# A change to a kernel

A Trainium2 kernel in raw Bass. Each change is traced through the code before it is run; then its result is given, and at the end why.

## The inputs

From the reference program:

~~~python
D_MODEL = 1024
BATCH = 1
SEQ = 512
DEPTH = 2
DEC_BATCH = 8
DEC_SEQ = 1
PAST_LEN = 256
PAGE_SIZE = 128
N_A = DEPTH // 2
N_B = DEPTH - N_A
HEAD_DIM = 64
N_HEADS = D_MODEL // (2 * HEAD_DIM)
QK_DIM = N_HEADS * 2 * HEAD_DIM
V_DIM = N_HEADS * 2 * HEAD_DIM
D_FF = ((8 * D_MODEL // 3 + 255) // 256) * 256
CONV_WIDTH = 31
ROPE_THETA = 10000.0
Q_BLOCK = 128
EPS = 1e-6
LAMBDA_STD = 0.1
kernel_name = "yoco_conformer_diffattn_step"
_drawn_inputs = setup_inputs
def setup_inputs(seed: int = 0) -> dict:
    key = jax.random.key(seed)
    ks = jax.random.split(key, 32)
    n_pages = PAST_LEN // PAGE_SIZE
    n_pool = (DEC_BATCH * n_pages * 5) // 4
    f32 = jnp.float32
    nrm = lambda k, shape, s: jax.random.normal(k, shape, f32) * s
    gain = lambda k, shape: 1.0 + 0.02 * jax.random.normal(k, shape, f32)
    page_table = jax.random.permutation(ks[5], n_pool)[:DEC_BATCH * n_pages]
    page_table = page_table.reshape(DEC_BATCH, n_pages).astype(jnp.int32)
    return {
        "x_prompt": nrm(ks[0], (BATCH, SEQ, D_MODEL), 1.0),
        "x_sample": nrm(ks[1], (DEC_BATCH, DEC_SEQ, D_MODEL), 1.0),
        "state_conv": nrm(ks[2], (N_A, DEC_BATCH, CONV_WIDTH - 1, D_MODEL), 0.5),
        "cache_k": nrm(ks[3], (n_pool, PAGE_SIZE, N_HEADS, 2 * HEAD_DIM), 1.0),
        "cache_v": nrm(ks[4], (n_pool, PAGE_SIZE, N_HEADS, 2 * HEAD_DIM), 1.0),
        "page_table": page_table,
        "norm_ffn": gain(ks[6], (DEPTH, 2, D_MODEL)),
        "ffn_w_in": nrm(ks[7], (DEPTH, 2, D_MODEL, 2 * D_FF), D_MODEL ** -0.5),
        "ffn_w_out": nrm(ks[8], (DEPTH, 2, D_FF, D_MODEL), D_FF ** -0.5),
        "norm_mix": gain(ks[9], (DEPTH, D_MODEL)),
        "conv_w_in": nrm(ks[10], (N_A, D_MODEL, 2 * D_MODEL), D_MODEL ** -0.5),
        "conv_b_in": nrm(ks[11], (N_A, 2 * D_MODEL), 0.02),
        "conv_dw": nrm(ks[12], (N_A, CONV_WIDTH, D_MODEL), CONV_WIDTH ** -0.5),
        "conv_dw_b": nrm(ks[13], (N_A, D_MODEL), 0.02),
        "conv_ln_g": gain(ks[14], (N_A, D_MODEL)),
        "conv_ln_b": nrm(ks[15], (N_A, D_MODEL), 0.02),
        "conv_w_out": nrm(ks[16], (N_A, D_MODEL, D_MODEL), D_MODEL ** -0.5),
        "conv_b_out": nrm(ks[17], (N_A, D_MODEL), 0.02),
        "kv_norm": gain(ks[18], (D_MODEL,)),
        "w_kv": nrm(ks[19], (D_MODEL, QK_DIM + V_DIM), D_MODEL ** -0.5),
        "w_q": nrm(ks[20], (N_B, D_MODEL, QK_DIM), D_MODEL ** -0.5),
        "lambda_q1": nrm(ks[21], (N_B, HEAD_DIM), LAMBDA_STD),
        "lambda_k1": nrm(ks[22], (N_B, HEAD_DIM), LAMBDA_STD),
        "lambda_q2": nrm(ks[23], (N_B, HEAD_DIM), LAMBDA_STD),
        "lambda_k2": nrm(ks[24], (N_B, HEAD_DIM), LAMBDA_STD),
        "subln_g": gain(ks[25], (N_B, 2 * HEAD_DIM)),
        "w_o": nrm(ks[26], (N_B, V_DIM, D_MODEL), V_DIM ** -0.5),
        "norm_final": gain(ks[27], (D_MODEL,)),
    }
def setup_inputs(seed=0):
    import zlib
    import numpy as np
    out = dict(_drawn_inputs(seed))
    spreads = {}
    factors = {'norm_ffn': 3.76,
     'norm_mix': 2.667,
     'conv_b_in': 2.754,
     'conv_ln_g': 3.259,
     'conv_ln_b': 2.867,
     'kv_norm': 2.906,
     'lambda_q1': 4.077,
     'lambda_k1': 6.874,
     'subln_g': 41.346,
     'norm_final': 9.702,
     'conv_b_out': 5.392}
    for name, (base, spread) in spreads.items():
        noise = np.random.default_rng([zlib.crc32(name.encode()), seed]).standard_normal(out[name].shape)
        drawn = base * np.exp(spread * noise) if base else spread * noise
        out[name] = __import__('jax').numpy.asarray(drawn.astype(out[name].dtype))
    for name, factor in factors.items():
        out[name] = (out[name] * factor).astype(out[name].dtype)
    return out
~~~

## The kernel

This version passes the check below. Parts that the changes do not touch are left out, as marked.

~~~python
import math
from contextlib import ExitStack
import numpy as np
import concourse.bass as bass
from concourse import mybir
from concourse.alu_op_type import AluOpType as ALU
F32 = mybir.dt.float32
F32R = mybir.dt.float32r
BF16 = mybir.dt.bfloat16
I32 = mybir.dt.int32
ACT = mybir.ActivationFunctionType
AX = mybir.AxisListType
P = 128
D = 1024
KD = D // P
SEQ = 512
NS = 8
T = SEQ + NS
HALF = T // 2
FF = 2816
KF = FF // P
HEADS = 8
HD = 64
CW = 31
PAST = 256
PAGE = 128
NPG = PAST // PAGE
# ... lines 28 to 33 left out
NEG = -1.0e30
VEC = {}
# ... lines 36 to 41 left out
C_ID, C_ROT, C_MASK, C_PAIR, C_EVEN, C_ODD = 0, P, 2 * P, 3 * P, 3 * P + HD, 3 * P + HD + 1
NCST = C_ODD + 1
# ... lines 44 to 46 left out
    def __init__(self, kind, tiles, chunks, per, weights, j=0):
        self.kind, self.tiles, self.chunks, self.per, self.weights, self.j = kind, tiles, chunks, per, weights, j
# ... lines 49 to 81 left out
def trunk(nc, xT, vec_d, cst_d, rope_d, lam_d, stateT, state, cache_k, cache_v, pages, w_in, w_out, c_in, c_out,
# ... lines 83 to 89 left out
    with ExitStack() as ctx:
        def sb(name, shape, dt=F32):
            return ctx.enter_context(nc.sbuf_tensor(name, shape, dt))
        def sem(name):
            return ctx.enter_context(nc.semaphore(name))
        cursor = [-(-nc.sbuf_base // 32) * 32]
        top = cursor[0]
        def place(name, shape, dt=F32, at=None):
            size = int(np.prod(shape[1:])) * (2 if dt == BF16 else 4)
            if at is None:
                at = cursor[0]
                cursor[0] += -(-size // 32) * 32
            where[name] = (at, at + -(-size // 32) * 32)
            return nc.alloc_sbuf_tensor_at(name, shape, dt, offset=at)
        where = {}
# ... lines 105 to 113 left out
        acc = place("acc", [P, T])
        sq = place("sq", [P, 2, T])
# ... lines 116 to 119 left out
        cst = place("cst", [P, NCST])
# ... lines 121 to 123 left out
        v_s = place("v_s", [P, HEADS, NS])
        neglam = place("neglam", [P, 1])
        pairco = place("pairco", [P, 1])
# ... lines 127 to 133 left out
        mx_s = place("mx_s", [P, 4])
# ... lines 135 to 143 left out
        XG, HH, HL = where["xg_hi"][0], where["h_hi"][0], where["h_lo"][0]
        room = MIX * T * 4
        def over(base, size, items):
            made, at = [], base
            for name, shape in items:
                made.append(place(name, shape, at=at))
                at = where[name][1]
            assert at <= base + size, (items, at - base - size)
            return made
# ... lines 153 to 157 left out
        past, = over(HH + (KF - STATE_TILES) * T * 4, STATE_TILES * T * 4, [("past", [P, KD, CW - 1, NS])])
        weighed, = over(where["sq"][0], 2 * T * 4, [("weighed", [P, CW - 1, NS])])
        k_new, = over(HL, room, [("k_new", [P, KD, T])])
        cs_k, v_tok = over(HH, room, [("cs_k", [P, 2, T]), ("v_tok", [P, KD, SEQ])])
        qT, cs_q, pr = over(HL, room, [("qT", [P, KD, T]), ("cs_q", [P, 2, T]), ("pr", [P, 2, 2, SEQ])])
        kT, at_n, aT, s_dec, p_dec, an_dec = over(HH, room, [
            ("kT", [P, KD, T]), ("at_n", [P, 2, SEQ]), ("aT", [P, 2, SEQ]), ("s_dec", [P, NPG, NS, 2 * HEADS]),
            ("p_dec", [P, PAST + 1]), ("an_dec", [P, NS, HEADS])])
        vT, page = over(XG, 2 * KD * T * 4, [("vT", [P, SEQ // P, D]), ("page", [P, 4, D])])
# ... lines 167 to 177 stand in the diff
        ps_rot = ps_all[:, 6:8, 0:HALF]
        def halves(ap):
            return ap.rearrange("p (a b) -> p a b", a=2)
        raw_full = [sem(f"raw_full{s}") for s in range(4)]
# ... lines 182 to 221 left out
        ln_scaled = sem("ln_scaled")
        ln_done = sem("ln_done")
        dve_self = sem("dve_self")
# ... lines 225 to 232 stand in the diff
        scores_done = sem("scores_done")
        max_done = sem("max_done")
        exp_done = sem("exp_done")
        a_done = sem("a_done")
        aT_done = sem("aT_done")
        aT_copied = sem("aT_copied")
# ... lines 239 to 241 left out
        o_lo_made = sem("o_lo_made")
        kprod_done = sem("kprod_done")
        kred_done = sem("kred_done")
        d_new, d_scores, d_max, d_exp, d_weights = (sem(n) for n in ("d_new", "d_scores", "d_max", "d_exp", "d_weights"))
        d_turned, d_turned_read, d_out, d_squared, d_stat, d_normed = (
            sem(n) for n in ("d_turned", "d_turned_read", "d_out", "d_squared", "d_stat", "d_normed"))
        d_inv, d_spread = sem("d_inv"), sem("d_spread")
        d_cleared, d_av_copied, d_av_turned = sem("d_cleared"), sem("d_av_copied"), sem("d_av_turned")
# ... lines 250 to 259 left out
        def groups(engine, ph, body, first=False, last=False):
# ... lines 261 to 282 left out
        def col(name, i):
            at = VEC[name] + i
            return vec[:, at:at + 1] if isinstance(at, int) else vec[:, bass.ds(at, 1)]
        def at(tensor, m):
# ... lines 287 to 294 left out
        MID_DVE = 10
        EARLY = 5
        Q0 = KIND["q"][0].unit0
# ... lines 298 to 309 stand in the diff
        def _(sp):
            def load_chunk(ph, g, c):
                n = ph.chunk0 + 4 * g + c
                if not (isinstance(n, int) and n < 4):
                    wait_then_address(sp, weights_ready, n - 3)
                dst = raw[:, c, 0:ph.tiles * P].rearrange("p (k c) -> p k c", c=P)
                sp.dma_start(dst, ph.weights(g, c)).then_inc(raw_full[c], 16)
            def page_of(i, cache):
                pg = sp.value_load(pages_s[0:1, i:i + 1], min_val=0, max_val=NPOOL - 1)
                return cache[bass.ds(pg, 1), :, :].rearrange("a t f -> (a t) f")
            def load_page(i):
                if i >= len(K_SLOTS):
                    sp.wait_ge(kprod_done, i - len(K_SLOTS) + 1)
                s = i % len(K_SLOTS)
                sp.dma_start(K_SLOTS[s], page_of(i, cache_k)).then_inc(k_page_full[s], 16)
            def load_q(b):
                if b >= 2:
# ... lines 327 to 338 stand in the diff
            for i in range(len(x_in)):
                k = slice(i * KD // len(x_in), (i + 1) * KD // len(x_in))
                sp.dma_start(x[:, k, :], xT[:, k, :]).then_inc(x_in[i], 16)
            load_chunk(first_chunk, 0, 1)
            sp.dma_start(cst[:, :], cst_d).then_inc(inputs, 16)
            sp.dma_start(lam_row[0:1, :, :], lam_d).then_inc(inputs, 16)
            sp.dma_start(pages_s[0:1, :], pages).then_inc(inputs, 16)
            load_chunk(first_chunk, 0, 2)
            load_chunk(first_chunk, 0, 3)
            sp.dma_start(past[:, :, :, :], stateT).then_inc(in_state, 16)
            for ph in phases:
                if ph.kind == "o":
                    for c in range(4):
                        load_chunk(ph, 0, c)
                    sp.wait_ge(chunk_used, ph.chunk0)
                    sp.wait_ge(rope_done, 2 * KD)
                    for i in range(NS * NPG):
                        load_page(i)
                        if i == 1:
# ... lines 358 to 364 stand in the diff
                elif ph.kind == "conv_in":
                    for g in range(ph.groups):
                        for c in range(4):
                            load_chunk(ph, g, c)
                else:
                    groups(sp, ph, lambda g: [load_chunk(ph, g, c) for c in range(4)
                                              if not (ph is first_chunk and isinstance(g, int))], first=ph is first_chunk)
            sp.wait_ge(kv_out, N_KV_OUT)
            sp.wait_ge(out_done, N_OUT)
        @block.tensor
        def _(pe):
            def chunk(ph, g, c, between=(), tiles=None, halves=(0, 1)):
# ... lines 377 to 379 left out
                slot = c % 2 if ph.per == 1 else c // 2
# ... lines 381 to 384 left out
                for k in tiles or range(ph.tiles):
# ... lines 386 to 398 left out
                    for i, (w, m) in enumerate(((w_hi, hi), (w_hi, lo), (w_lo, hi))):
                        for s in halves:
                            mm = nc.tensor.matmul(unit[slot][:, s, :], w[:, c % 2, k * P:(k + 1) * P],
                                                  m[:, s * HALF:(s + 1) * HALF], start=kk == 0 and i == 0,
                                                  stop=kk == ph.per * ph.tiles - 1 and i == 2)
                if halves[-1] == 1:
                    mm.then_inc(chunk_used, 1)
            def mean(m, src, out):
                for s in range(2):
                    mm = nc.tensor.matmul(out[:, s, :], ones_d[:, :], src[:, s * HALF:(s + 1) * HALF],
                                          start=m == 0, stop=m == KD - 1)
                return mm
            def tap_products(m):
# ... lines 412 to 415 left out
                for i in range(n):
                    if i % PE_TAPS == 0:
                        pe.wait_ge(diag_made, PE_TAPS * m + min(i + PE_TAPS, n))
                    mm = nc.tensor.matmul(ps_all[:, 4 + m % 2, :], diagonal(m, i), glu[:, m % 2, v + i:v + i + SEQ],
                                          start=i == 0, stop=i == n - 1)
                mm.then_inc(pe_tapped, 1)
# ... lines 422 to 424 left out
            def layer_norm(made):
                tap_products(KD - 1)
                for m in range(KD - 3, KD):
                    mm = conv_mean(m)
                mm.then_inc(mean_done, 1)
                pe.wait_ge(rstd_made, made)
                for m in range(KD):
                    pe.wait_ge(squared, 2 * KD + m + 1)
                    mm = mean(m, sq[:, m % 2, :], ps_stat)
                    if m < KD - 1:
                        mm.then_inc(sq_used, 1)
                mm.then_inc(var_done, 1)
            def variance(sums, free):
# ... lines 438 to 442 left out
                for s in range(2):
                    mm = nc.tensor.matmul(ps_stat[:, s, :], ones_d[:, :], acc[:, s * HALF:(s + 1) * HALF], start=True, stop=True)
                mm.then_inc(var_done, 1)
            def turn_v(m):
# ... lines 447 to 451 left out
                for t in range(SEQ // P):
                    mm = nc.tensor.transpose(ps_all[:, 6, t * P:(t + 1) * P], t_gate[:, m % 2, t * P:(t + 1) * P],
                                             cst[:, C_ID:C_ID + P])
                mm.then_inc(v_turned, 1)
            def scores(s):
                h, t = divmod(s, SEQ // P)
                keys = (t + 1) * P
                if s >= 2:
                    pe.wait_ge(exp_done, s - 1)
                for c in range(2):
                    rows = slice(c * HD, (c + 1) * HD)
                    nc.tensor.matmul(ps_all[:, 2 * (s % 2) + c, 0:keys], qT[rows, h, t * P:(t + 1) * P],
                                     kT[rows, h, 0:keys], start=True, stop=False)
                for c in range(2):
                    mm = nc.tensor.matmul(ps_all[:, 2 * (s % 2) + c, keys - P:keys], ident_b[:, :], mask_b[:, :],
                                          start=False, stop=True)
# ... lines 468 to 477 stand in the diff
                h, t = divmod(s, SEQ // P)
                pe.wait_ge(aT_copied, s + 1)
                if s:
                    pe.wait_ge(o_taken, s)
                for k in range(t + 1):
                    mm = nc.tensor.matmul(ps_all[:, 6, t * P:(t + 1) * P], aT[:, s % 2, k * P:(k + 1) * P],
                                          vT[:, k, h * P:(h + 1) * P], start=k == 0, stop=k == t)
                mm.then_inc(o_done, 1)
            def turn_o(h):
                pe.wait_ge(o_normed, h + 1)
                if h:
                    pe.wait_ge(o_lo_made, h)
                for t in range(SEQ // P):
                    mm = nc.tensor.transpose(ps_all[:, 7, t * P:(t + 1) * P], o_raw[h % 2][:, t, :], cst[:, C_ID:C_ID + P])
                mm.then_inc(o_turned, 1)
            def turn_q():
                for h in range(HEADS):
# ... lines 495 to 527 stand in the diff
                turn_q()
                pe.wait_ge(drained, Q0 + KD)
                pe.wait_ge(in_kt, 16)
                pe.wait_ge(mask_made, 2)
# ... lines 532 to 534 left out
                for s in range(STEPS + 4):
                    if s + 2 < STEPS:
                        scores(s + 2)
                    if s < STEPS:
                        turn_a(s)
                    if 1 <= s <= STEPS:
                        if s == 1:
                            pe.wait_ge(in_vt, 16)
# ... lines 543 to 564 stand in the diff
                                 ).then_inc(d_stat, 1)
                o = KIND["o"][0]
                chunk(o, 0, 0, tiles=range(KD // 2), halves=(0,))
                pe.wait_ge(d_inv, 2)
                nc.tensor.matmul(ps_all[:, 4, 0:HD], inv[0:HD, 0:1].broadcast_to([HD, P]), cst[0:HD, C_ID:C_ID + HD],
                                 start=True, stop=True).then_inc(d_spread, 1)
                chunk(o, 0, 0, tiles=range(KD // 2, KD), halves=(0,))
                chunk(o, 0, 1, halves=(0,))
# ... lines 573 to 616 left out
        def _(act):
            def round_hi(ph, g, c):
# ... lines 619 to 623 left out
                nc.scalar.activation(w_hi[:, c % 2, 0:w], raw[:, c, 0:w], ACT.Copy).then_inc(hi_made, 1)
# ... lines 625 to 695 left out
            def conv_in(ph):
# ... lines 697 to 734 left out
                for m in range(KD):
                    act.wait_ge(ln_scaled, m + 1)
                    nc.scalar.activation(t_act[:, m % 2, :], t_gate[:, m % 2, :], ACT.Silu, scale=col("ln_g", m),
                                         bias=col("ln_b", m)).then_inc(ln_done, 1)
                    act.wait_ge(ln_done, m + 1)
                    nc.scalar.activation(h_hi[:, MIX + m, :], t_act[:, m % 2, :], ACT.Copy).then_inc(h_hi_made, 1)
            def swap(r, u):
                act.wait_ge(drained, u + 1)
                for b in range(4):
                    to, of = b * (HD // 2), (b ^ 1) * (HD // 2)
                    act.dma_start(t_out[to:to + HD // 2, r % 2, :], t_gate[of:of + HD // 2, r % 2, :]).then_inc(swapped[r % 2], 16)
# ... lines 746 to 759 left out
            def store_v(m):
                act.wait_ge(v_turned, m + 1)
                nc.scalar.activation(v_tok[:, m, :], ps_all[:, 6, :], ACT.Copy).then_inc(v_copied, 1)
# ... lines 763 to 765 left out
            def v(ph):
# ... lines 767 to 776 left out
                act.dma_start(vs_d, v_s[:, :, :]).then_inc(kv_out, 16)
            def attention():
                def exps(s):
                    keys = (s % 4 + 1) * P
# ... lines 781 to 783 left out
                    for c in range(2):
                        e = nc.scalar.activation(pr[:, s % 2, c, 0:keys], ps_all[:, 2 * (s % 2) + c, 0:keys], ACT.Exp,
                                                 bias=nmx[:, s % 2, c:c + 1],
                                                 accum_out=lsum[:, s // 4 % 2, s % 4, c:c + 1])
                    e.then_inc(exp_done, 1)
                act.wait_ge(q_turned, 1)
                nc.scalar.activation(kprod[0:NS, :].rearrange("p (a c) -> p a c", a=2), ps_all[0:NS, 4:6, :], ACT.Copy
# ... lines 791 to 794 left out
                for s in range(STEPS + 5):
                    if s + 1 < STEPS:
                        exps(s + 1)
# ... lines 798 to 809 stand in the diff
                        o_t = ps_all[:, 6, t * P:(t + 1) * P]
                        nc.scalar.activation(junk[:, :], o_t, ACT.Square, accum_out=ssq[:, h % 2, t:t + 1])
                        nc.scalar.activation(o_raw[h % 2][:, t, :], o_t, ACT.Copy).then_inc(o_taken, 1)
                    h, t = divmod(s - 8, 4)
                    if t == 0 and 0 <= h < HEADS:
# ... lines 815 to 823 stand in the diff
                                     ACT.Copy, scale=sub_g[:, 0:1]).then_inc(o_hi_made, 1)
            for ph in phases:
                if fresh(ph) and ph is not phases[0]:
# ... lines 827 to 844 left out
        def _(dve):
            links = [0]
            def link(instruction):
                links[0] += 1
                instruction.then_inc(dve_self, 1)
                dve.wait_ge(dve_self, links[0])
# ... lines 851 to 857 left out
            def ahead(ph, g, c):
                to = coming(ph, g, c)
# ... lines 860 to 865 left out
            def rms():
                step = 2 * made[0]
# ... lines 868 to 871 left out
                dve.wait_ge(newton, step + 1)
                nc.vector.scalar_tensor_tensor(acc[:, :], acc[:, :], -0.5, rstd[:, :], ALU.mult, ALU.mult).then_inc(newton, 1)
                dve.wait_ge(newton, step + 2)
                nc.vector.scalar_tensor_tensor(rstd[:, :], acc[:, :], 1.5, rstd[:, :], ALU.add, ALU.mult).then_inc(rstd_made, 1)
# ... lines 876 to 883 left out
            for m in range(1, KD):
# ... lines 885 to 887 left out
                nc.vector.tensor_tensor(acc[:, :], acc[:, :], sq[:, m % 2, :], ALU.add).then_inc(summed, 2 if m == 1 else 1)
# ... lines 889 to 982 left out
            def conv_in(ph):
# ... lines 984 to 1022 left out
                for m in range(KD):
                    nc.vector.tensor_tensor(t_gate[:, m % 2, :], conv[:, m, :], rstd[:, :], ALU.mult).then_inc(ln_scaled, 1)
# ... lines 1025 to 1027 left out
            def rotary(ph):
                r0 = 0 if ph.kind == "k" else KD
                cs = cs_k if ph.kind == "k" else cs_q
                def sine(r):
                    dve.wait_ge(swapped[r % 2], 64 * (r // 2 + 1))
                    nc.vector.tensor_tensor(t_out[:, r % 2, :], t_out[:, r % 2, :], cs[:, 1, :], ALU.mult).then_inc(sin_done, 1)
                for g in range(ph.groups):
                    for c in range(4):
# ... lines 1036 to 1039 left out
                        if ph.kind == "q":
                            nc.vector.scalar_tensor_tensor(halves(t_gate[:, r % 2, :]), unit[c % 2], SCALE, halves(rstd[:, :]),
                                                           ALU.mult, ALU.mult).then_inc(drained, 1)
# ... lines 1043 to 1066 left out
            def attention():
                def maxima(s):
                    keys = (s % 4 + 1) * P
                    dve.wait_ge(scores_done, s + 1)
                    nc.vector.tensor_reduce(nmx[:, s % 2, :], ps_all[:, 2 * (s % 2):2 * (s % 2) + 2, 0:keys], AX.X, ALU.max,
                                            negate=True).then_inc(max_done, 1)
                def combine(s):
                    e, keys = s % 2, (s % 4 + 1) * P
                    dve.wait_ge(exp_done, s + 1)
                    both = lsum[:, s // 4 % 2, s % 4, :]
                    link(nc.vector.reciprocal(coef[:, e:e + 1], both[:, 1:2]))
                    link(nc.vector.scalar_tensor_tensor(coef[:, e:e + 1], coef[:, e:e + 1], neglam[:, 0:1], both[:, 0:1], ALU.mult, ALU.mult))
                    if s >= 2:
                        dve.wait_ge(aT_done, s - 1)
# ... lines 1081 to 1109 stand in the diff
                    if s < STEPS:
                        combine(s)
                    if s + 2 < STEPS:
                        maxima(s + 2)
                    h, t = divmod(s - 5, 4)
                    if t == 0 and 0 <= h < HEADS:
                        l0 = lsum[:, h % 2, :, 0]
                        link(nc.vector.scalar_tensor_tensor(var[:, 0:SEQ // P], l0, EPS, l0, ALU.mult, ALU.mult))
                        dve.wait_ge(o_taken, SEQ // P * (h + 1))
                        nc.vector.scalar_tensor_tensor(var[:, 0:SEQ // P], ssq[:, h % 2, :], 1.0 / P, var[:, 0:SEQ // P],
                                                       ALU.mult, ALU.add).then_inc(o_var, 1)
                    h, t = divmod(s - 8, 4)
                    if t == 0 and 0 <= h < HEADS:
# ... lines 1123 to 1136 stand in the diff
                        dve.wait_ge(k_page_full[i % len(K_SLOTS)], 16 * (i // len(K_SLOTS) + 1))
                        if g == 0:
                            dve.wait_ge(qb_full[b % 2], 16 * (b // 2 + 1))
                        nc.vector.tensor_tensor(kprod[:, :], K_SLOTS[i % len(K_SLOTS)], qb[:, b % 2, :], ALU.mult
                                                ).then_inc(kprod_done, 1)
                        dve.wait_ge(kprod_done, i + 1)
# ... lines 1143 to 1151 stand in the diff
                dve.wait_ge(d_spread, 1)
                nc.vector.tensor_tensor(dec_n[:, :], ps_all[:, 4, 0:HD], dec_o[:, :], ALU.mult).then_inc(d_normed, 1)
                dve.wait_ge(o_hi_made, HEADS + 1)
                nc.vector.scalar_tensor_tensor(h_lo[:, MIX:KF, SEQ:T], dec_n[:, :].rearrange("p (h b) -> p h b", h=HEADS),
                                               sub_g[:, 0:1], h_hi[:, MIX:KF, SEQ:T], ALU.mult, ALU.subtract).then_inc(o_lo_made, 1)
# ... lines 1157 to 1178 left out
        def _(pool):
            nc.gpsimd.memset(ones_d[:, :], 1.0 / D).then_inc(const_done, 1)
# ... lines 1181 to 1198 left out
            def up(ph):
                def body(g):
                    for q in range(2):
                        p = ph.pair0 + 2 * g + q
                        pool.wait_ge(act_done, p + 1)
                        nc.gpsimd.tensor_tensor(t_gate[:, q, :], t_act[:, q, :], rstd[:, :], ALU.mult).then_inc(act_scaled, 1)
# ... lines 1205 to 1217 left out
            def rotary(ph):
                r0, u0 = (0, K0) if ph.kind == "k" else (KD, Q0)
                cs, out = (cs_k, k_new) if ph.kind == "k" else (cs_q, qT)
                def both(r):
                    pool.wait_ge(sin_done, r + 1)
                    pool.wait_ge(cos_done, r + 1)
                    nc.gpsimd.tensor_tensor(out[:, r - r0, :], t_act[:, r % 2, :], t_out[:, r % 2, :], ALU.add
                                            ).then_inc(rope_done, 1)
                pool.wait_ge(in_rope[ph.kind == "q"], 16)
                for r in range(r0, r0 + KD):
                    pool.wait_ge(drained, u0 + r - r0 + 1)
                    nc.gpsimd.tensor_tensor(t_act[:, r % 2, :], t_gate[:, r % 2, :], cs[:, 0, :], ALU.mult).then_inc(cos_done, 1)
                    if r > r0:
                        both(r - 1)
# ... lines 1232 to 1237 stand in the diff
                    power(SEQ // P).then_inc(o_inv, 1)
                    pool.wait_ge(o_inv, h + 1)
                    nc.gpsimd.tensor_tensor(o_raw[h % 2], o_raw[h % 2], inv[:, 0:SEQ // P].unsqueeze(2).broadcast_to([P, SEQ // P, P]),
# ... lines 1241 to 1248 stand in the diff
                power(1, HD).then_inc(d_inv, 1)
            def power(n, rows=P):
                return nc.gpsimd.tensor_tensor(inv[0:rows, 0:n], var[0:rows, 0:n], minus_half[0:rows, 0:n], ALU.pow)
            for ph in phases:
# ... lines 1253 to 1261 left out
                elif ph.kind == "v":
                    for m in range(KD):
                        pool.wait_ge(drained, V0 + m + 1)
                        nc.gpsimd.tensor_copy(v_s[:, m, :], t_gate[:, m % 2, SEQ:T]).then_inc(vs_copied, 1)
                else:
                    add_squares()
def kernel(**inputs):
# ... lines 1269 to 1274 left out
    rows = np.concatenate([a[n].reshape(-1, P) for n in (
# ... lines 1276 to 1279 left out
    cst = np.concatenate([np.eye(P, dtype=f32), rot, np.where(i[None, :] > i[:, None], NEG, 0.0).astype(f32),
# ... lines 1281 to 1310 left out
    y, k, v_s, tail = tokens(r["y"]), tokens(r["k_new_out"]), tokens(r["v_new_s"]), tokens(r["conv_tail"])
# ... lines 1312 to 1316 left out
~~~

## The check

Each version is built for the chip and then run in the instruction-level simulator with its race detector on. The run must end, and the outputs must be finite and agree with the reference within bounds. A version can fail by a data race, a semaphore race, a deadlock, NaN or inf, wrong values, a read of memory that it has not written, or a refusal by the build. The simulator fills memory that was never written with NaN and refuses most reads of bytes that still belong to an earlier tile. The race detector takes semaphore waits and drains, with what follows from them, as order. Queue order serves between TensorE's matmuls and transposes, except in the row-tile case below; on another engine it does not order a compute instruction's write after an earlier compute instruction's read, whatever the distance. It also counts as data races, when nothing orders them, two engines on one PSUM bank and 32-partition quadrant, reads included; two matmuls from different row tiles of one tiling mode into one bank and quadrant; and two Pool instructions in which different Q7 cores both read or both write the same 16 partitions, the cores being counted from each operand's start partition. A wait on an engine's compute instruction covers its earlier compute instructions. Most reads of SBUF or PSUM bytes last written under another tensor's name are refused, padding included.

## Change 1, to the kernel above

~~~diff
--- before.py
+++ after.py
@@ -167,11 +167,13 @@
         page_4, = over(where["cs_q"][0], 2 * T * 4, [("page_4", [P, D])])
         tg0 = where["t_gate"][0]
         qb, kprod = over(tg0, 6 * T * 4, [("qb", [P, 2, D]), ("kprod", [P, D])])
-        av, = over(XG, SEQ // P * D * 4, [("av", [P, D])])
-        at_dec, own, dec_o, dec_sq, dec_n, fold, z_dec = over(tg0 + D * 4, 2 * D * 4, [("at_dec", [P, NPG, NS, HD + HEADS])] + [
-            (n, [P, HD]) for n in ("own", "dec_o", "dec_sq", "dec_n", "fold")] + [("z_dec", [P, NS, HEADS, 2])])
-        K_SLOTS = [page[:, i, :] for i in range(4)] + [page_4[:, :]]
-        V_SLOTS = K_SLOTS + [qb[:, 0, :]]
+        av, = over(XG, SEQ // P * D * 4, [("av", [P, SEQ])])
+        own, dec_o, dec_sq, dec_n, z_dec = over(where["sq"][0], T * 4, [
+            (n, [P, HD]) for n in ("own", "dec_o", "dec_sq", "dec_n")] + [("z_dec", [P, NS, HEADS, 2])])
+        at_dec = [place("at_dec0", [P, NS * HD], at=where["acc"][0]), place("at_dec1", [P, NS * HD], at=where["sq"][0] + T * 4)]
+        K_SLOTS = [page[:, i, :] for i in range(3)]
+        V_ALL = K_SLOTS + [page[:, 3, :], page_4[:, :]]
+        BATCH = NS // 2
         ps_all = ctx.enter_context(nc.psum_tensor("ps_all", [P, 8, 512], F32))
         unit = [ps_all[:, 2 * s:2 * s + 2, 0:HALF] for s in range(2)]
         ps_stat = ps_all[:, 4:6, 0:HALF]
@@ -225,8 +227,8 @@
         in_kt, in_vt = sem("in_kt"), sem("in_vt")
         vec_in = sem("vec_in")
         x_in = [sem(f"x_in{i}") for i in range(4)]
-        k_page_full = [sem(f"k_page_full{s}") for s in range(5)]
-        v_page_full = [sem(f"v_page_full{s}") for s in range(6)]
+        k_page_full = [sem(f"k_page_full{s}") for s in range(3)]
+        v_page_full = [sem(f"v_page_full{i}") for i in range(NS * NPG)]
         q_turned, q_copied, q_stored = sem("q_turned"), sem("q_copied"), sem("q_stored")
         qb_full = [sem(f"qb_full{s}") for s in range(2)]
         v_page_used = sem("v_page_used")
@@ -298,12 +300,21 @@
         K0 = KIND["k"][0].unit0
         V0 = KIND["v"][0].unit0
         STEPS = HEADS * (SEQ // P)
-        SCORES_AT = NS * NPG + 8
-        TURN_AT = SCORES_AT + 4
+        SCORES_AT = (BATCH * NPG + 4, NS * NPG + 4)
+        TURN_AT = tuple(s + 2 for s in SCORES_AT)
+        V_AT = {17: 0, 19: 1, 21: 2, 23: 3, 25: 4, 27: 5, 29: 6, 31: 7}
         def shares(m):
             return LAST_TAPS if isinstance(m, int) and m == KD - 1 else (DVE_TAPS, PE_TAPS)
         def diagonal(m, i):
             return diag[:, (m + i // PE_TAPS) % 2 if isinstance(m, int) else m, i % PE_TAPS, :]
+        def v_slot(i):
+            n = BATCH * NPG
+            if i < n:
+                return len(K_SLOTS) + i % 2, (i - 2 if i >= 2 else None)
+            j = (i - n) % len(V_ALL)
+            if i - n >= len(V_ALL):
+                return j, i - len(V_ALL)
+            return j, (n - 2 + j - len(K_SLOTS) if j >= len(K_SLOTS) else None)
         def fresh(ph):
             return ph.kind in ("up", "conv_in", "k", "q") and not (ph.kind == "up" and ph.j == 2)
         @block.sync
@@ -327,12 +338,12 @@
                     sp.wait_ge(kprod_done, NPG * (b - 1))
                 sp.dma_start(qb[:, b % 2, :], q_dram[b:b + 1, :].broadcast_to([P, D])).then_inc(qb_full[b % 2], 16)
             def load_v_page(i):
-                if i == 0:
+                slot, before = v_slot(i)
+                if slot < len(K_SLOTS) and before is None:
                     sp.wait_ge(kprod_done, NS * NPG)
-                if i >= len(V_SLOTS):
-                    sp.wait_ge(v_page_used, i - len(V_SLOTS) + 1)
-                s = i % len(V_SLOTS)
-                sp.dma_start(V_SLOTS[s], page_of(i, cache_v)).then_inc(v_page_full[s], 16)
+                if before is not None:
+                    sp.wait_ge(v_page_used, NPG * (before // NPG + 1))
+                sp.dma_start(V_ALL[slot], page_of(i, cache_v)).then_inc(v_page_full[i], 16)
             first_chunk = phases[0]
             sp.dma_start(vec[:, :], vec_d).then_inc(vec_in, 16)
             load_chunk(first_chunk, 0, 0)
@@ -358,7 +369,10 @@
                             sp.wait_ge(q_stored, 16)
                         if i % NPG == 1:
                             load_q(i // NPG)
-                    for i in range(NS * NPG):
+                        if i == 3:
+                            load_v_page(0)
+                            load_v_page(1)
+                    for i in range(2, NS * NPG):
                         load_v_page(i)
                     for c in range(4):
                         load_chunk(ph, 1, c)
@@ -468,10 +482,10 @@
                 mm.then_inc(scores_done, 1)
             def turn_a(s):
                 pe.wait_ge(a_done, s + 1)
-                if s >= 2:
-                    pe.wait_ge(aT_copied, s - 1)
+                if s:
+                    pe.wait_ge(aT_copied, s)
                 for k in range(s % (SEQ // P) + 1):
-                    mm = nc.tensor.transpose(ps_all[:, 4 + s % 2, k * P:(k + 1) * P],
+                    mm = nc.tensor.transpose(ps_all[:, 4, k * P:(k + 1) * P],
                                              at_n[:, s % 2, k * P:(k + 1) * P], cst[:, C_ID:C_ID + P])
                 mm.then_inc(aT_done, 1)
             def values(s):
@@ -495,33 +509,32 @@
                     mm = nc.tensor.transpose(ps_all[0:NS, 4 + h // 4, h % 4 * P:(h % 4 + 1) * P], qT[:, h, SEQ:T],
                                              cst[:, C_ID:C_ID + P])
                 mm.then_inc(q_turned, 1)
-            def sample_scores():
-                pe.wait_ge(o_lo_made, (SCORES_AT - 7) // 4 + 1)
-                pe.wait_ge(kred_done, NS * NPG)
-                pe.wait_ge(d_new, 3)
+            def sample_scores(n):
+                rows, mine = slice(n * HD, (n + 1) * HD), slice(n * BATCH, (n + 1) * BATCH)
+                pe.wait_ge(o_lo_made, (SCORES_AT[n] - 8) // 4 + 1)
+                pe.wait_ge(kred_done, BATCH * NPG * (n + 1))
                 for g in range(NPG):
-                    nc.tensor.transpose(ps_all[:, 7, g * P:(g + 1) * P], s_dec[:, g].rearrange("p b j -> p (b j)"),
-                                        cst[:, C_ID:C_ID + P])
-                nc.tensor.matmul(ps_all[:, 7, PAST:PAST + 1], z_dec[:, :, :, :].rearrange("p b h c -> p (b h c)"),
+                    nc.tensor.matmul(ps_all[rows, 7, g * P:(g + 1) * P], s_dec[:, g, mine].rearrange("p b j -> p (b j)"),
+                                     cst[:, C_ID:C_ID + P], start=True, stop=True)
+                nc.tensor.matmul(ps_all[rows, 7, PAST:PAST + 1], z_dec[:, mine].rearrange("p b h c -> p (b h c)"),
                                  ones_d[:, 0:1], start=True, stop=True).then_inc(d_scores, 1)
-            def turn_samples():
-                pe.wait_ge(o_lo_made, (TURN_AT - 7) // 4 + 1)
-                pe.wait_ge(d_weights, 1)
+            def turn_samples(n):
+                rows, half = slice(n * HD, (n + 1) * HD), HD // 2
+                pe.wait_ge(d_weights, n + 1)
                 for g in range(NPG):
-                    nc.tensor.matmul(ps_all[:, 7, g * HD:(g + 1) * HD], p_dec[:, g * P:(g + 1) * P],
-                                     cst[:, C_PAIR:C_PAIR + HD], start=True, stop=True)
-                nc.tensor.matmul(ps_all[:, 7, 2 * HD:3 * HD], p_dec[:, PAST:PAST + 1].broadcast_to([P, P]),
-                                 cst[:, C_PAIR:C_PAIR + HD], start=True, stop=True).then_inc(d_turned, 1)
+                    nc.tensor.matmul(ps_all[:, 7, g * HD:g * HD + half], p_dec[rows, g * P:(g + 1) * P],
+                                     cst[rows, C_PAIR + n * half:C_PAIR + (n + 1) * half], start=True, stop=True)
+                nc.tensor.matmul(ps_all[:, 7, 2 * HD:2 * HD + half], p_dec[rows, PAST:PAST + 1].broadcast_to([HD, P]),
+                                 cst[rows, C_PAIR + n * half:C_PAIR + (n + 1) * half], start=True, stop=True).then_inc(d_turned, 1)
             def sample_values(b):
+                pe.wait_ge(d_turned_read, b // BATCH + 1)
                 for g in range(NPG):
-                    i = NPG * b + g
-                    pe.wait_ge(v_page_full[i % len(V_SLOTS)], 16 * (i // len(V_SLOTS) + 1))
-                for c in range(2):
-                    for g in range(NPG):
-                        weights = at_dec[:, g].rearrange("p b c -> p (b c)")[:, b * HD:(b + 1) * HD]
-                        mm = nc.tensor.matmul(ps_all[g * HD:(g + 1) * HD, 2 + c, :], weights,
-                                              V_SLOTS[(NPG * b + g) % len(V_SLOTS)][:, c * SEQ:(c + 1) * SEQ],
-                                              start=b == 0, stop=b == NS - 1)
+                    pe.wait_ge(v_page_full[NPG * b + g], 16)
+                for g in range(NPG):
+                    for c in range(2):
+                        mm = nc.tensor.matmul(ps_all[c * HD:(c + 1) * HD, 5, :], at_dec[g][:, b * HD:(b + 1) * HD],
+                                              V_ALL[v_slot(NPG * b + g)[0]][:, c * SEQ:(c + 1) * SEQ],
+                                              start=b == 0 and g == 0, stop=b == NS - 1 and g == NPG - 1)
                 mm.then_inc(v_page_used, NPG)
             def attention():
                 pe.wait_ge(rope_done, 2 * KD)
@@ -543,22 +556,23 @@
                         values(s - 1)
                     h, t = divmod(s - 7, 4)
                     if t == 0 and 0 <= h < HEADS:
-                        if SCORES_AT < s <= SCORES_AT + 4:
-                            pe.wait_ge(d_exp, 1)
-                        if TURN_AT < s <= TURN_AT + 4:
-                            pe.wait_ge(d_turned_read, 1)
+                        for n in range(2):
+                            if TURN_AT[n] < s <= TURN_AT[n] + 4:
+                                pe.wait_ge(d_turned_read, n + 1)
                         turn_o(h)
-                    if s == SCORES_AT:
-                        sample_scores()
-                    if s == TURN_AT:
-                        turn_samples()
-                    if s >= STEPS:
-                        for b in range(*((0, 2), (2, 4), (4, 6), (6, NS))[s - STEPS]):
-                            sample_values(b)
-                pe.wait_ge(d_av_copied, 2)
+                    if s in SCORES_AT:
+                        pe.wait_ge(d_new, 3)
+                        sample_scores(SCORES_AT.index(s))
+                    if s in TURN_AT:
+                        turn_samples(TURN_AT.index(s))
+                    if s in V_AT:
+                        sample_values(V_AT[s])
+                pe.wait_ge(d_av_copied, 1)
                 for h in range(HEADS):
-                    mm = nc.tensor.matmul(ps_all[:, 6, h * NS:(h + 1) * NS], av[:, h * P:(h + 1) * P],
-                                          fold[:, h:HD:HEADS], start=True, stop=True)
+                    at_f, c = h % 4 * P, h // 4
+                    rows = slice(c * HD, (c + 1) * HD)
+                    mm = nc.tensor.matmul(ps_all[:, 6, h * NS:(h + 1) * NS], av[rows, at_f:at_f + P],
+                                          cst[rows, C_ID + c * HD + h:C_ID + (c + 1) * HD:HEADS], start=True, stop=True)
                 mm.then_inc(d_av_turned, 1)
                 pe.wait_ge(d_squared, 1)
                 nc.tensor.matmul(ps_all[0:HD, 4, 0:1], dec_sq[:, :], ones_d[:, 0:1], start=True, stop=True
@@ -798,12 +812,14 @@
                     if s < STEPS:
                         keys = (s % 4 + 1) * P
                         act.wait_ge(aT_done, s + 1)
-                        nc.scalar.activation(aT[:, s % 2, 0:keys], ps_all[:, 4 + s % 2, 0:keys], ACT.Copy
+                        nc.scalar.activation(aT[:, s % 2, 0:keys], ps_all[:, 4, 0:keys], ACT.Copy
                                              ).then_inc(aT_copied, 1)
-                    if s == SCORES_AT + 1:
-                        act.wait_ge(d_max, 1)
-                        nc.scalar.activation(p_dec[:, :], ps_all[:, 7, 0:PAST + 1], ACT.Exp, bias=mx_s[:, 1:2],
-                                             accum_out=mx_s[:, 2:3]).then_inc(d_exp, 1)
+                    if s - 1 in SCORES_AT:
+                        n = SCORES_AT.index(s - 1)
+                        rows = slice(n * HD, (n + 1) * HD)
+                        act.wait_ge(d_max, n + 1)
+                        nc.scalar.activation(p_dec[rows, :], ps_all[rows, 7, 0:PAST + 1], ACT.Exp, bias=mx_s[rows, 1:2],
+                                             accum_out=mx_s[rows, 2:3]).then_inc(d_exp, 1)
                     if 1 <= s <= STEPS:
                         h, t = divmod(s - 1, 4)
                         act.wait_ge(o_done, s)
@@ -815,9 +831,7 @@
                         act.wait_ge(o_turned, h + 1)
                         nc.scalar.activation(h_hi[:, MIX + h, 0:SEQ], ps_all[:, 7, :], ACT.Copy, scale=sub_g[:, 0:1]
                                              ).then_inc(o_hi_made, 1)
-                act.wait_ge(v_page_used, NS * NPG)
-                nc.scalar.activation(av[:, SEQ:D], ps_all[:, 3, :], ACT.Copy).then_inc(d_av_copied, 1)
-                act.wait_ge(d_out, 2)
+                act.wait_ge(d_out, 1)
                 nc.scalar.activation(dec_sq[:, :], dec_o[:, :], ACT.Square).then_inc(d_squared, 1)
                 act.wait_ge(d_normed, 1)
                 nc.scalar.activation(h_hi[:, MIX:KF, SEQ:T], dec_n[:, :].rearrange("p (h b) -> p h b", h=HEADS),
@@ -1081,29 +1095,36 @@
                     nc.vector.scalar_tensor_tensor(at_n[:, e, 0:keys], pr[:, e, 1, 0:keys], coef[:, e:e + 1], pr[:, e, 0, 0:keys],
                                                    ALU.mult, ALU.add).then_inc(a_done, 1)
                 def own_scores():
-                    nc.vector.tensor_tensor(fold[:, :], cst[:, C_ID:C_ID + HD], cst[:, C_ID + HD:C_ID + P], ALU.add)
                     nc.vector.memset(z_dec[:, :, :, :], 0.0).then_inc(d_new, 1)
                     dve.wait_ge(d_new, 1)
                     for c in range(2):
                         rows = slice(c * HD, (c + 1) * HD)
                         nc.vector.scalar_tensor_tensor(z_dec[rows, :, :, c].rearrange("p b h -> p h b"), qT[rows, :, SEQ:T], float(D),
                                                        kT[rows, :, SEQ:T], ALU.mult, ALU.mult).then_inc(d_new, 1)
-                def sample_maxima():
-                    dve.wait_ge(d_scores, 1)
-                    nc.vector.tensor_reduce(mx_s[:, 1:2], ps_all[:, 7, 0:PAST + 1], AX.X, ALU.max, negate=True).then_inc(d_max, 1)
-                def sample_weights():
-                    dve.wait_ge(d_exp, 1)
-                    link(nc.vector.reciprocal(mx_s[:, 3:4], mx_s[:, 2:3]))
-                    link(nc.vector.tensor_tensor(mx_s[:, 0:1], mx_s[:, 3:4], pairco[:, :], ALU.mult))
-                    nc.vector.tensor_scalar(p_dec[:, :], p_dec[:, :], mx_s[:, 0:1], None, ALU.mult).then_inc(d_weights, 1)
-                def take_weights():
-                    dve.wait_ge(d_turned, 1)
-                    dve.wait_ge(d_cleared, 1)
-                    link(nc.vector.tensor_copy(an_dec[:, :, :], ps_all[:, 7, 2 * HD:3 * HD].rearrange("p (b h) -> p b h", b=NS)))
-                    nc.vector.tensor_copy(at_dec[:, :, :, 0:HEADS], ps_all[:, 7, 0:2 * HD].rearrange("p (g b h) -> p g b h", g=NPG, b=NS)
-                                          ).then_inc(d_turned_read, 1)
-                    nc.vector.tensor_tensor(own[:, :].rearrange("p (h b) -> p h b", h=HEADS), an_dec[:, :, :].rearrange("p b h -> p h b"),
-                                            v_s[:, :, :], ALU.mult).then_inc(d_out, 1)
+                def sample_maxima(n):
+                    rows = slice(n * HD, (n + 1) * HD)
+                    dve.wait_ge(d_scores, n + 1)
+                    nc.vector.tensor_reduce(mx_s[rows, 1:2], ps_all[rows, 7, 0:PAST + 1], AX.X, ALU.max, negate=True).then_inc(d_max, 1)
+                def sample_weights(n):
+                    rows = slice(n * HD, (n + 1) * HD)
+                    dve.wait_ge(d_exp, n + 1)
+                    link(nc.vector.reciprocal(mx_s[rows, 3:4], mx_s[rows, 2:3]))
+                    link(nc.vector.tensor_tensor(mx_s[rows, 0:1], mx_s[rows, 3:4], pairco[rows, :], ALU.mult))
+                    nc.vector.tensor_scalar(p_dec[rows, :], p_dec[rows, :], mx_s[rows, 0:1], None, ALU.mult).then_inc(d_weights, 1)
+                def take_weights(n):
+                    mine = slice(n * BATCH, (n + 1) * BATCH)
+                    dve.wait_ge(d_turned, n + 1)
+                    dve.wait_ge(d_cleared, 2)
+                    half, step = HD // 2, HD + HEADS
+                    for g in range(NPG):
+                        first = (n * BATCH * step - n * HD, n * HD)
+                        to = at_dec[g][:, first[0]:first[0] + BATCH * step].rearrange("p (b c) -> p b c", c=step)
+                        nc.vector.tensor_copy(to[:, :, first[1]:first[1] + HEADS],
+                                              ps_all[:, 7, g * HD:g * HD + half].rearrange("p (b h) -> p b h", b=BATCH))
+                    link(nc.vector.tensor_copy(an_dec[:, mine, :], ps_all[:, 7, 2 * HD:2 * HD + half].rearrange("p (b h) -> p b h", b=BATCH)))
+                    nc.vector.tensor_tensor(own[:, :].rearrange("p (h b) -> p h b", h=HEADS)[:, :, mine],
+                                            an_dec[:, mine, :].rearrange("p b h -> p h b"), v_s[:, :, mine], ALU.mult
+                                            ).then_inc(d_turned_read, 1)
                 maxima(0)
                 maxima(1)
                 for s in range(STEPS + 6):
@@ -1123,14 +1144,14 @@
                         dve.wait_ge(o_hi_made, h + 1)
                         nc.vector.scalar_tensor_tensor(h_lo[:, MIX + h, 0:SEQ], ps_all[:, 7, :], sub_g[:, 0:1], h_hi[:, MIX + h, 0:SEQ],
                                                        ALU.mult, ALU.subtract).then_inc(o_lo_made, 1)
-                    if s == 4 + NS * NPG:
+                    if s == 3:
                         own_scores()
-                    if s == SCORES_AT + 1:
-                        sample_maxima()
-                    if s == SCORES_AT + 2:
-                        sample_weights()
-                    if s == TURN_AT + 1:
-                        take_weights()
+                    if s - 1 in SCORES_AT:
+                        sample_maxima(SCORES_AT.index(s - 1))
+                    if s - 2 in SCORES_AT:
+                        sample_weights(SCORES_AT.index(s - 2))
+                    if s - 1 in TURN_AT:
+                        take_weights(TURN_AT.index(s - 1))
                     if 4 <= s < 4 + NS * NPG:
                         i = s - 4
                         b, g = divmod(i, NPG)
@@ -1143,9 +1164,9 @@
                         nc.vector.tensor_reduce(s_dec[:, g, b, :], kprod[:, :].rearrange("p (j d) -> p j d", d=HD), AX.X,
                                                 ALU.add).then_inc(kred_done, 1)
                 dve.wait_ge(v_page_used, NS * NPG)
-                nc.vector.tensor_copy(av[:, 0:SEQ], ps_all[:, 2, :]).then_inc(d_av_copied, 1)
+                nc.vector.tensor_copy(av[:, :], ps_all[:, 5, :]).then_inc(d_av_copied, 1)
                 dve.wait_ge(d_av_turned, 1)
-                dve.wait_ge(d_out, 1)
+                dve.wait_ge(d_turned_read, 2)
                 nc.vector.tensor_tensor(dec_o[:, :], ps_all[:, 6, 0:HD], own[:, :], ALU.add).then_inc(d_out, 1)
                 dve.wait_ge(d_stat, 1)
                 nc.vector.tensor_scalar(var[0:HD, 0:1], ps_all[0:HD, 4, 0:1], D / P, EPS, ALU.mult, ALU.add).then_inc(d_inv, 1)
@@ -1232,6 +1253,8 @@
                 both(r0 + KD - 1)
             def attention():
                 pool.wait_ge(chunk_used, KIND["o"][0].chunk0)
+                for g in range(NPG):
+                    nc.gpsimd.memset(at_dec[g][:, :], 0.0).then_inc(d_cleared, 1)
                 pool.dma_start(vT[:, :, :], v_d.rearrange("(t p) f -> p t f", p=P)).then_inc(in_vt, 16)
                 def head_power(h):
                     pool.wait_ge(o_var, h + 1)
@@ -1241,8 +1264,6 @@
                                             ALU.mult).then_inc(o_normed, 1)
                 for h in range(NS * NPG // 4):
                     head_power(h)
-                pool.wait_ge(kred_done, NS * NPG)
-                nc.gpsimd.memset(at_dec[:, :, :, :], 0.0).then_inc(d_cleared, 1)
                 for h in range(NS * NPG // 4, HEADS):
                     head_power(h)
                 pool.wait_ge(d_inv, 1)
~~~

### Trace

1. Hunks in order.
- Placement: `av` shrinks to [P, SEQ]; `own`…`z_dec` move onto the first half of `sq`; `at_dec` becomes two [P, 512] tiles, on `acc` and the second half of `sq`; K slots 5→3, V slots `V_ALL` of 5.
- Semaphores: three `k_page_full`, sixteen `v_page_full`, one per page.
- Schedule: `SCORES_AT` = (12, 20), `TURN_AT` = (14, 22), `V_AT` from 17 to 31; new `v_slot`.
- Sync: V pages 0 and 1 load after K page 3; reuse waits on `v_page_used`.
- TensorE: `turn_a` uses bank 4 only; scores and weights run in two batches of samples on 64 rows each; `sample_values` accumulates in bank 5; the final fold takes 64 rows per head into bank 6.
- ScalarE: exp per batch, `av` half-copy removed, `d_out` 2→1.
- VectorE: per-batch maxima, weights, `take_weights`; `own_scores` at s=3; one `av` copy.
- Pool: `at_dec` memsets moved to the start of `attention`.

2. Do the overlays fit and are they free? `at_dec` tiles hold 8*64*4 = 2048 bytes against T*4 = 2080. The first half of `sq` takes 4*256 + 512 = 1536. Pool's memset follows `pool.wait_ge(chunk_used, ...)`, and its rotary has already waited on `drained` for q, a VectorE instruction later than the `rms()` that uses `acc`. The printed accesses to `acc` and `sq` precede it.

3. Are the `at_dec` columns right? For n=1 the slice starts at 4*72-64 = 224 and ends at 512; column 64 within it gives 288 = 4*72. Sample b therefore lands at 72b+h, ending at 511. Window b*64 sees offset 8b+h, so output row is 8b+h. Every other column is zero from the two memsets, awaited by `dve.wait_ge(d_cleared, 2)`. Sample 3's window ends at 256, below the 288 that batch 1 writes, so reads at s=17 to 23 do not meet that write.

4. Can the earlier schedule deadlock? At PE s=12, `sample_scores(0)` wants `o_lo_made` 2 and `kred_done` 8. The eighth reduction is VectorE step 11. `o_lo_made` 2 is VectorE step 12, needing `o_hi_made` 2 from ScalarE step 12, which needs `o_turned` 2 (PE s=11), `aT_done` 13 and `o_done` 12, both issued in PE s=12 before the sample work. At s=14 `d_weights` 1 comes from VectorE step 14 after `d_exp` 1, ScalarE step 13. At s=15 `turn_o(2)` waits `d_turned_read` 1 from VectorE step 15, whose `maxima(17)` needs only `scores(17)`, issued at the head of PE s=15. The second batch has the same shape at 20, 22 and 23. No cycle.

5. Bank 7 sharing: the scores follow the last `o_lo_made` read; exp follows `d_max`; `turn_samples` follows `d_weights`; `turn_o` follows `d_turned_read`, put on the last VectorE instruction of `take_weights`, which covers the earlier PSUM copies. `turn_samples(0)` and `(1)` use row tiles 0 and 64 of that bank, but `d_turned_read` 1 and `d_weights` 2 stand between them. Closed.

6. V page slots. Page 2 takes slot 3, before=0, waiting `v_page_used` 2 from `sample_values(0)` at s=17. Page 8 takes slot 0 and waits `kprod_done` 16. Page 11 takes slot 3, before=6, waiting 8. Page 15 takes slot 2, before=10, waiting 12, before sample 7 at s=31. Each `v_page_full[i]` receives one 16, so no wait is ambiguous and every needed use precedes its load.

7. Bank 5: `turn_q` used banks 4 and 5; ScalarE's copy out precedes its later exps, on which PE waits through `exp_done`. `turn_a` no longer touches bank 5. `sample_values` has K=128 and outputs at rows 0 and 64: different column tiles, same full row tile. The first `start` of each c clears only its own quadrants, as the Trainium skill's PSUM page states for the zero region. Sums hold.

8. `turn_a` with one bank: `aT_copied` s guards the previous read in bank 4. `own_scores` at s=3 reads `qT` and `kT` after `scores_done`, behind PE's waits on `rope_done` and `in_kt`. The `av` copy over `vT` comes after VectorE waited `o_taken` 32, so `values(31)` has finished. Closed.

9. Now the fold. Does its use of 64 rows matter?
`rows = slice(c * HD, (c + 1) * HD)` with `c = h // 4`, then `nc.tensor.matmul(ps_all[:, 6, h * NS:(h + 1) * NS], av[rows, at_f:at_f + P], cst[rows, ...]`.
h=0: rows 0–63, columns 0–7 of bank 6, all 128 partitions. h=3: rows 0–63, columns 24–31. h=4: rows 64–127, columns 32–39. h=7: rows 64–127, columns 56–63.
The arithmetic is right: identity rows c*64+8b+h select sample b for head h, matching `own`'s h*8+b.

10. Is h=4 ordered after h=3? The operands start at partitions 0 and 64, so the row tiles differ, in one mode of 64 rows by 128 columns. All outputs are in bank 6 and cover all four quadrants. The only wait is `pe.wait_ge(d_av_copied, 1)` before the loop; the only increment is `d_av_turned` after it. Nothing lies between heads 3 and 4. The Trainium skill's PSUM page says different row tiles may not access the same PSUM bank at the same time and that software must synchronise them. Disjoint columns do not help, since the hazard is by bank and quadrant. The previous fold had K=128, one row tile. By contrast, `scores` sends its two row halves to different banks.

11. Other ordering at the end: bank 6 was last read by ScalarE at `o_taken` 32, reached by PE through `o_normed` 8 in `turn_o(7)`. ScalarE's square waits `d_out` 1, and VectorE waits `d_turned_read` 2 for `own`. These hold.

12. Weighing: the slots, batches and overlays close by their waits. The fold's h=3 and h=4 matmuls meet in bank 6 from two row tiles on every schedule, with no semaphore between them, and the check counts that as a data race. The forecast is a data race on the PSUM bank.

Verdict before the run: it fails with a data race (chance of passing: 5 in 100).

### Result

The version failed with a data race.

~~~text
PsumBankConflict: PSUM bank conflict (core 0): PE WRITE(ps_all) and the earlier PE WRITE(ps_all) both use PSUM bank 6, partitions 0-31, and nothing orders them: the earlier instruction is PE instruction #12334 and engine PE is only synchronized with PE instructions through #12330. PSUM collision: two Tensor Engine matmuls from different row tiles (stationary operands at SBUF partitions 0 and 64, tiling mode 64x128) write the same PSUM bank quadrant (partitions 0-127 and 0-127) without ordering. The PE array runs different row tiles of one tiling mode concurrently; on trn2 this is NRT error 1004 (PSUM_COLLISION) at 4 or more fp32 columns per matmul and silently wrong sums at 1-2 columns.
Prior Instruction I-7439 :  PE Matmult out=[dt.float32@ps_all_set+3096:[[4096, 128], [1, 8]]] in=[dt.float32@cst_64_set+3:[[450, 64], [8, 8]], dt.float32@av_111_set+384:[[512, 64], [1, 128]]] start_tensor_calc=True stop_tensor_calc=True tile_size=(64, 128) tile_position=(0, 0) 
Current Instruction I-7440 :  PE Matmult out=[dt.float32@ps_all_set+3104:[[4096, 128], [1, 8]]] in=[dt.float32@cst_64_set+28868:[[450, 64], [8, 8]], dt.float32@av_111_set+32768:[[512, 64], [1, 128]]] start_tensor_calc=True stop_tensor_calc=True tile_size=(64, 128) tile_position=(64, 0) 
~~~

## Trying a fix

Step 10 found this. Offsets 3096 and 3104 of `ps_all` are bank 6, columns 24 and 32, so I-7439 is h=3 and I-7440 is h=4, at `tile_position` (0, 0) and (64, 0). The repair tried gives all eight folds one row tile.

~~~diff
--- before.py
+++ after.py
@@ -571,7 +571,6 @@
                 for h in range(HEADS):
                     at_f, c = h % 4 * P, h // 4
-                    rows = slice(c * HD, (c + 1) * HD)
-                    mm = nc.tensor.matmul(ps_all[:, 6, h * NS:(h + 1) * NS], av[rows, at_f:at_f + P],
-                                          cst[rows, C_ID + c * HD + h:C_ID + (c + 1) * HD:HEADS], start=True, stop=True)
+                    mm = nc.tensor.matmul(ps_all[:, 6, h * NS:(h + 1) * NS], av[:, at_f:at_f + P],
+                                          cst[:, C_ID + c * HD + h:C_ID + (c + 1) * HD:HEADS], start=True, stop=True)
                 mm.then_inc(d_av_turned, 1)
                 pe.wait_ge(d_squared, 1)
~~~

With all 128 partitions in both operands, every fold uses the same full row tile, so queue order serves. The identity columns `c * HD + h + 8b` are zero outside row `c * HD + 8b + h`, and `av` is wholly written from bank 5's two halves, so the other rows add finite values times zero. No count changes. A fault in the decode tail or a later reuse of `acc` and `sq` could still show, but the printed waits there close. Chance of passing: 84 in 100.

The patched version passed the check.

The pass confirms the cure: all eight folds share one full row tile, and no order is added. The patch gives up the fold's 64-row contraction and keeps the rest of the change; no other printed place needs mending. The forecast's "the printed waits there close" claims too much for the later reuse of `acc` and `sq`, whose next writers are largely in left-out lines. The patched version was not run on a chip.

## Why change 1 failed

TensorE's queue order does not serve across row tiles of one tiling mode in one bank and quadrant, and disjoint columns there do not help: the check's text and the Trainium skill's PSUM page state it. Before the change every fold contracted over all 128 partitions, so one row tile held them in order.

A chip would be harmed too: the message and that page give error 1004 at four or more fp32 columns, and each matmul writes eight. The chip outcome is not run.

The trace in hindsight. The forecast was right. Step 10 decided it, on the facts of step 9. Step 2 rests partly on left-out lines: where `rms()` stands before the q drains is not printed. Its last sentence holds only for the phases before attention; the norms after attention use `acc` and `sq` again, and the step does not treat them. The patched version keeps the two batches, the V slots and the overlays of steps 2 to 8 unchanged, so the simulator's pass settles those doubts for the check, not for a chip.

To carry over. When matmuls contract over row slices that start at different partitions, check that those from different row tiles of one tiling mode write different PSUM banks or different quadrants, or have between them a TensorE wait that covers the earlier matmul, or an explicit drain; disjoint columns of one bank and quadrant are not enough.
